# A change to a kernel

A Trainium2 kernel in raw Bass. Each change is traced through the code before it is run; then its result is given, and at the end why.

## The inputs

From the reference program:

~~~python
D_MODEL = 2048
BATCH = 1
SEQ = 256
DEPTH = 1
DEC_BATCH = 8
DEC_SEQ = 1
PAST_LEN = 1024
PAGE_SIZE = 128
N_META = 16
N_HEADS = 8
N_KV_HEADS = 2
HEAD_DIM = 128
ATTN_WIDTH = N_HEADS * HEAD_DIM
KV_WIDTH = N_KV_HEADS * HEAD_DIM
N_IDX_HEADS = 16
IDX_DIM = 64
TOPK_MAX = 256
POOL_WINDOWS = (2, 4, 8, 16)
POOL_WIDTH = D_MODEL - ATTN_WIDTH
POOL_GROUP = POOL_WIDTH // len(POOL_WINDOWS)
POOL_BUF = max(POOL_WINDOWS) - 1
MIX_WIDTH = ATTN_WIDTH + POOL_WIDTH
D_FF = 5632
CONV_WIDTH = 3
Q_BLOCK = 128
RMS_EPS = 1e-6
Q_END = ATTN_WIDTH
K_END = Q_END + KV_WIDTH
V_END = K_END + KV_WIDTH
IQ_END = V_END + N_IDX_HEADS * IDX_DIM
IK_END = IQ_END + IDX_DIM
IW_END = IK_END + N_IDX_HEADS
IN_COLS = IW_END + POOL_WIDTH
IN_OFFSETS = (Q_END, K_END, V_END, IQ_END, IK_END, IW_END)
kernel_name = "hymba_dsa_pool_convffn_step"
_drawn_inputs = setup_inputs
def setup_inputs(seed: int = 0) -> dict:
    key = jax.random.key(seed)
    ks = jax.random.split(key, 24)
    f32 = jnp.float32
    n_pages = PAST_LEN // PAGE_SIZE
    n_used = DEC_BATCH * n_pages
    n_pool = n_used + max(1, n_used // 4)
    nrm = lambda k, shape, s: jax.random.normal(k, shape, f32) * s
    page_table = jax.random.permutation(ks[0], n_pool)[:n_used].reshape(DEC_BATCH, n_pages).astype(jnp.int32)
    return {
        "x_prompt": nrm(ks[1], (BATCH, SEQ, D_MODEL), 1.0),
        "x_sample": nrm(ks[2], (DEC_BATCH, DEC_SEQ, D_MODEL), 1.0),
        "cache_k": nrm(ks[3], (DEPTH, n_pool, PAGE_SIZE, N_KV_HEADS, HEAD_DIM), 1.0),
        "cache_v": nrm(ks[4], (DEPTH, n_pool, PAGE_SIZE, N_KV_HEADS, HEAD_DIM), 1.0),
        "cache_kidx": nrm(ks[5], (DEPTH, n_pool, PAGE_SIZE, IDX_DIM), 1.0),
        "state_pool": nrm(ks[6], (DEPTH, DEC_BATCH, POOL_BUF, POOL_WIDTH), 1.0),
        "state_conv": nrm(ks[7], (DEPTH, DEC_BATCH, CONV_WIDTH - 1, 2 * D_FF), 1.0),
        "page_table": page_table,
        "meta_tokens": nrm(ks[8], (N_META, D_MODEL), 1.0),
        "w_in": nrm(ks[9], (DEPTH, D_MODEL, IN_COLS), D_MODEL ** -0.5),
        "w_o": nrm(ks[10], (DEPTH, MIX_WIDTH, D_MODEL), MIX_WIDTH ** -0.5),
        "pool_w": nrm(ks[11], (DEPTH, len(POOL_WINDOWS), POOL_GROUP, POOL_GROUP), POOL_GROUP ** -0.5),
        "pool_scale": 1.0 + nrm(ks[12], (DEPTH, POOL_WIDTH), 0.1),
        "g_mix_pre": 1.0 + nrm(ks[13], (DEPTH, D_MODEL), 0.02),
        "g_mix_post": 1.0 + nrm(ks[14], (DEPTH, D_MODEL), 0.02),
        "g_ffn_pre": 1.0 + nrm(ks[15], (DEPTH, D_MODEL), 0.02),
        "g_ffn_post": 1.0 + nrm(ks[16], (DEPTH, D_MODEL), 0.02),
        "w_up": nrm(ks[17], (DEPTH, D_MODEL, 2 * D_FF), D_MODEL ** -0.5),
        "conv_w": nrm(ks[18], (DEPTH, CONV_WIDTH, 2 * D_FF), CONV_WIDTH ** -0.5),
        "conv_b": nrm(ks[19], (DEPTH, 2 * D_FF), 0.01),
        "w_down": nrm(ks[20], (DEPTH, D_FF, D_MODEL), D_FF ** -0.5),
    }
def setup_inputs(seed=0):
    import zlib
    import numpy as np
    out = dict(_drawn_inputs(seed))
    spreads = {}
    factors = {'g_mix_post': 3.373, 'g_ffn_pre': 2.814, 'g_ffn_post': 4.982, 'conv_b': 6.811}
    for name, (base, spread) in spreads.items():
        noise = np.random.default_rng([zlib.crc32(name.encode()), seed]).standard_normal(out[name].shape)
        drawn = base * np.exp(spread * noise) if base else spread * noise
        out[name] = __import__('jax').numpy.asarray(drawn.astype(out[name].dtype))
    for name, factor in factors.items():
        out[name] = (out[name] * factor).astype(out[name].dtype)
    return out
~~~

## The kernel

This version passes the check below. Parts that the changes do not touch are left out, as marked.

~~~python
from contextlib import ExitStack
import concourse.bass as bass
from concourse import mybir
import numpy as np
F32 = mybir.dt.float32
F32R = mybir.dt.float32r
I32 = mybir.dt.int32
U32 = mybir.dt.uint32
ALU = mybir.AluOpType
ACT = mybir.ActivationFunctionType
AX = mybir.AxisListType
P = 128
D_MODEL, SEQ, DB, PAST, PAGE = 2048, 256, 8, 1024, 128
N_META, HEADS, KV, HD = 16, 8, 2, 128
IDX_HEADS, IDX_DIM = 16, 64
POOL_WIDTH, POOL_BUF, D_FF = 1024, 15, 5632
TOPK_MAX, EPS = 256, 1e-6
WINDOWS = (2, 4, 8, 16)
TP = N_META + SEQ
T = TP + DB
CONV = 3
L = N_META - (CONV - 1)
TU = T - L
TG = T - N_META
KM = D_MODEL // P
PAGES = PAST // PAGE
CTX = PAST + 1
TOPK_P = min(TOPK_MAX, TP // 4)
TOPK_S = min(TOPK_MAX, CTX // 4)
FT = D_FF // P
# ... lines 31 to 33 left out
SENT = -(-TOPK_P // 8) * 8 - TOPK_P
S_AT = [0, 128 + SENT, 384 + 2 * SENT]
S_W = 656 + 3 * SENT
A_AT = [0, 128, 384]
NEG = -3e38
BIG = 3e38
MASKED = -1e30
RING = 4
CW = 8 * P
C_IK = 0
C_IQ = C_IK + 2
C_PROJ = C_IQ + 16
C_WOP = C_PROJ + 40
C_WOA = C_WOP + 16
# ... lines 48 to 50 left out
T_IK, T_IQ = 0, 1
T_PROJ = T_IQ + 8
T_WOP = T_PROJ + 20
# ... lines 54 to 59 left out
CWT, CBT = 72, 72 + 3 * 2 * FT
PAR_W = CBT + 2 * FT
IDN, ONE, HREP, BLK, EXP8, M64, INV, DIX = 0, 128, 256, 384, 392, 456, 464, 528
CON_W = 529
# ... lines 64 to 82 left out
class Steps:
    def __init__(self, eng, sem):
        self.eng, self.sem, self.n, self.turn = eng, sem, 0, 0
    def then(self, ins):
        ins.then_inc(self.sem, 1)
        self.n += 1
    def wait(self):
        self.eng.wait_ge(self.sem, self.turn + self.n)
    def link(self, ins):
        self.then(ins)
        self.wait()
def build_program(nc, a):
    ctx = ExitStack()
    def sem(name):
        return ctx.enter_context(nc.semaphore(name))
# ... lines 98 to 102 left out
    par = sb("par", [P, PAR_W])
    con = sb("con", [P, CON_W])
# ... lines 105 to 110 left out
    h_hi = sb("h_hi", [P, KM, T], F32R, at_h)
    h_lo = sb("h_lo", [P, KM, T], F32R, at_h)
# ... lines 113 to 118 left out
    qbd = sb("qbd", [P, 2 * DB * 64], at=at_1)
    qnew = sb("qnew", [P, 2 * 64], at=at_1)
    kT = sb("kT", [P, KV, T], at=at_1)
    vT = sb("vT", [P, KV, T], at=at_1)
    vrow = sb("vrow", [P, 3, KV * HD], at=at_1)
    vnew = sb("vnew", [DB, KV * HD], at=at_1)
    ikT = sb("ikT", [IDX_DIM, T], at=at_1)
# ... lines 126 to 135 left out
    mxs = sb("mxs", [64, 5], at=at_1)
    dens = sb("dens", [64, 5], at=at_1)
    pnm = sb("pnm", [64, DB], at=at_1)
    pnew = sb("pnew", [DB, 64], at=at_1)
# ... lines 140 to 143 left out
    S = sb("S", [P, S_W], at=at_1)
    W = sb("W", [P, S_W], at=at_1)
    Ss = sb("Ss", [DB, CTX], at=at_1)
    Ws = sb("Ws", [DB, CTX], at=at_1)
    kidx = cache_ring[:, :].rearrange("p (b s) -> p b s", b=PAIRS)
    vring = cache_ring[:, :].rearrange("p (r g e) -> p r g e", r=2, g=PAGES)
    U = mixed[:, 0:8 * (POOL_BUF + T)].rearrange("p (j t) -> p j t", j=8)
    UW = POOL_BUF + TP
# ... lines 152 to 157 stand in the diff
    iqbd = short[:, 2432:2432 + PAIRS * P]
    relus = short[:, 2944:2944 + CTX]
    diff = short[:, 0:8 * T].rearrange("p (j t) -> p j t", j=8)
    prob = short[:, 0:1312].rearrange("p (r s) -> p r s", r=2)
    probT = short[:, 1312:1312 + 864].rearrange("p (r s) -> p r s", r=2)
    probs = short[0:64, 2176:2176 + CTX]
    outs = cst_free[0:HEADS, :].rearrange("h (b e) -> h b e", b=DB)
    probsT = short[:, 3204:3204 + 512].rearrange("p (g c) -> p g c", g=PAGES)
    x0 = part
    partf = part[:, :, :].rearrange("p k t -> p (k t)")
    poolw = partf[:, 0:2048].rearrange("p (g k d) -> p g k d", g=4, k=2)
# ... lines 169 to 174 left out
    cst = sb("cst", [P, 2, 2 * FT, DB], at=at_2)
# ... lines 176 to 184 left out
    bank = [ctx.enter_context(nc.psum_tensor(f"bank{i}", [P, 512], F32)) for i in range(8)]
# ... lines 186 to 196 left out
    tile_freed = sem("tile_freed")
    x_loaded = [sem(f"x_loaded{i}") for i in range(4)]
    par_loaded = sem("par_loaded")
    con_loaded = sem("con_loaded")
    s_loaded = sem("s_loaded")
    pt_loaded = sem("pt_loaded")
    poolw_loaded = sem("poolw_loaded")
    kix_ready = sem("kix_ready")
# ... lines 205 to 211 stand in the diff
    cst_loaded = sem("cst_loaded")
    stored = sem("stored")
    u_stored = sem("u_stored")
    copied = sem("copied")
    zeroed = sem("zeroed")
# ... lines 217 to 232 left out
    sidx_done = sem("sidx_done")
# ... lines 234 to 237 left out
    vrow_ready = sem("vrow_ready")
    diff_ready = sem("diff_ready")
    pmix_done = sem("pmix_done")
    pmix_hi = sem("pmix_hi")
    pmix_lo = sem("pmix_lo")
# ... lines 243 to 249 left out
    pv_done = sem("pv_done")
    o_hi = sem("o_hi")
    o_lo = sem("o_lo")
    kq_used = sem("kq_used")
    vq_used = sem("vq_used")
    smask_ready = sem("smask_ready")
    sscore_done = sem("sscore_done")
# ... lines 257 to 262 left out
    spv_done = sem("spv_done")
# ... lines 264 to 289 left out
    def hi_chunk(act_eng, r, cj, width=CW):
        s = cj % RING
        act_eng.wait_ge(raw_loaded[s], 16 * (r + cj // RING + 1))
        if cj >= RING:
            act_eng.wait_ge(chunk_used, 4 * r + cj - RING + 1)
        nc.scalar.activation(hi[:, s, 0:width], raw[:, s, 0:width], ACT.Copy).then_inc(hi_ready, 1)
    def lo_chunk(eng, ops, done, r, cj, width=CW):
# ... lines 297 to 305 left out
    with nc.Block() as block:
        @block.sync
        def _(sp):
            def load(r, cj, src, width=CW):
                if not isinstance(r, int):
                    lo_wait(sp, r - 1, cj) if cj >= C_UP else lo_wait(sp, r, cj - RING)
                elif 4 * r + cj >= RING:
                    lo_wait(sp, 0, 4 * r + cj - RING)
                sp.dma_start(raw[:, cj % RING, 0:width], src).then_inc(raw_loaded[cj % RING], 16)
            for j in range(2):
                load(0, C_IK + j, a["w_ik"][:, j * 8 * IKW:(j + 1) * 8 * IKW], 8 * IKW)
            def pages(n):
                page = sp.value_load(ptrow[0:1, bass.ds(n, 1)], min_val=0, max_val=a["cache_k"].shape[0] - 1)
                sp.dma_start(kscr[n], a["cache_k"][page]).then_inc(scr_loaded, 16)
                sp.dma_start(vscr[n], a["cache_v"][page]).then_inc(scr_loaded, 16)
            w_in = a["w_in"]
            def load_in(r, cj, t):
                for j in range(2):
                    load(r, cj + j, w_in[t, :, j * CW:(j + 1) * CW])
            load_in(0, C_IQ, 0)
            sp.wait_ge(pt_loaded, 48)
# ... lines 327 to 378 stand in the diff
            load_up(0)
            with sp.Fori(1, FT) as i:
                load_up(i)
            def load_down(i, t):
                for j in range(6):
                    c0, c1 = DOWN_CUT[j], DOWN_CUT[j + 1]
                    load(3 * i, C_DOWN + 6 * t + j, a["w_down"][2 * i + t, :, c0 * P:c1 * P], (c1 - c0) * P)
# ... lines 386 to 388 left out
            for k in range(0, KM, 2):
                in_pool = sum(n <= k + 1 for n in Y_POOL)
                sp.wait_ge(y_ready, k + 2 - in_pool)
                if in_pool:
                    sp.wait_ge(y_pool, in_pool)
                sp.dma_start(a["y"][:, k:k + 2, :], o2[:, k:k + 2, :]).then_inc(stored, 16)
            sp.wait_ge(stored, 16 * (4 + KM // 2))
            sp.wait_ge(u_stored, 16)
            sp.wait_ge(copied, 32)
        @block.gpsimd
        def _(pool):
            nc.gpsimd.memset(iqbd, 0.0).then_inc(zeroed, 1)
            nc.gpsimd.memset(qbd[:, :], 0.0).then_inc(zeroed, 1)
            nc.gpsimd.memset(qnew[:, :], 0.0).then_inc(zeroed, 1)
            nc.gpsimd.memset(U[:, :, 0:POOL_BUF], 0.0).then_inc(zeroed, 1)
            pool.wait_ge(kix_ready, 1)
            kidx_rows = a["cache_kidx"]
            for b in range(PAIRS):
                for g in range(PAGES):
                    n = b * PAGES + g
                    nc.gpsimd.indirect_dma_start(
                        kidx[:, b, g * PAGE:(g + 1) * PAGE], None, kidx_rows,
                        bass.IndirectOffsetOnAxis(ap=kix[:, n:n + 1], axis=0)).then_inc(kidx_loaded, 16)
            with pool.Fori(0, (C_UP - C_PROJ) // 4) as i:
                for j in range(4):
# ... lines 414 to 420 stand in the diff
            with pool.Fori(1, FT) as i:
                for j in (0, 2):
                    lo_chunk(pool, nc.gpsimd, lo_pool, i, C_UP + j)
            with pool.Fori(0, KM // 2) as i:
                for j in range(0, 12, 2):
                    lo_chunk(pool, nc.gpsimd, lo_pool, 3 * i, C_DOWN + j, down_width(C_DOWN + j))
            for k in Y_POOL:
                pool.wait_ge(o_scaled, KM + k + 1)
                nc.gpsimd.tensor_tensor(o2[:, k, :], x2[:, k, :], o2[:, k, :], ALU.add).then_inc(y_pool, 1)
        @block.scalar
        def _(act_eng):
            ae = act_eng
            st = Steps(ae, act_step)
            for n in range(4):
                ae.dma_start(x0[:, 4 * n:4 * n + 4, :], a["x"][:, 4 * n:4 * n + 4, :]).then_inc(x_loaded[n], 16)
                if n == 0:
                    ae.dma_start(par[:, :], a["par"]).then_inc(par_loaded, 16)
                    ae.dma_start(con[:, :], a["con"]).then_inc(con_loaded, 16)
                    ae.dma_start(ptab[0:64, :], a["pages_even"].broadcast_to([64, PAIRS * PAGES])).then_inc(pt_loaded, 16)
                    ae.dma_start(ptab[64:128, :], a["pages_odd"].broadcast_to([64, PAIRS * PAGES])).then_inc(pt_loaded, 16)
# ... lines 441 to 486 left out
            for h in range(12, 16):
                relu_head(h, h % 2)
                hi_chunk(ae, 0, C_PROJ + h - 12)
            ae.wait_ge(sidx_done, 1)
            nc.scalar.activation(relus[:, 0:512], bank[4][:, :], ACT.Relu, scale=IDX_SCALE).then_inc(srelu_done, 1)
# ... lines 492 to 515 stand in the diff
                ae.wait_ge(soft_in, h + 1)
                for n, (q0, nq, nk) in enumerate(QT):
# ... lines 518 to 550 stand in the diff
                if j >= 2:
                    ae.wait_ge(sq_used, KM + j - 2)
                nc.scalar.activation(sq[:, j % 2, L:], part[:, j, L:], ACT.Square).then_inc(sq_ready, 1)
            root(2, L)
            for k in range(KM):
                ae.wait_ge(xt_ready, k + 1)
                nc.scalar.activation(h_hi[:, k, L:], x1[:, k, L:], ACT.Copy,
                                     scale=par[:, G3 + k:G3 + k + 1]).then_inc(h_hi_ready, 1)
                ae.wait_ge(sq_used, 2 * KM + k - 2)
                nc.scalar.activation(sq[:, k % 2, L:], x1[:, k, L:], ACT.Square).then_inc(sq_ready, 1)
            ae.dma_start(xscr, x1[:, :, N_META:]).then_inc(x_spilled, 16)
            root(3, L)
            def conv_bias(r, p, v):
                f = 2 * r + v
                ae.wait_ge(up_ready, f + 1)
                nc.scalar.activation(act[:, v, :], up[:, p, v, CONV - 1:], ACT.Identity,
                                     scale=par[:, bass.ds(CWT + 4 * FT + f, 1)],
                                     bias=par[:, bass.ds(CBT + f, 1)]).then_inc(act_ready, 1)
# ... lines 569 to 611 left out
        def _(dve):
            st = Steps(dve, dve_step)
            mul = ALU.mult
# ... lines 615 to 653 left out
            def index_queries(t):
# ... lines 655 to 658 left out
                for e in range(2):
                    h = 2 * t + e
                    src = slice(64 * e, 64 * e + 64)
# ... lines 662 to 666 left out
                for e in range(2):
                    src = slice(64 * e, 64 * e + 64)
                    ins = nc.vector.tensor_tensor(iq[:, 2 * (t % 2) + e, :], ps[src, 0:T], rms[src, :], mul)
# ... lines 670 to 674 left out
            def index_sum(h):
                dve.wait_ge(relu_ready, h + 1)
                for n, (q0, nq, nk) in enumerate(QT):
                    acc = S[0:nq, S_AT[n]:S_AT[n] + nk]
                    ins = nc.vector.scalar_tensor_tensor(
# ... lines 680 to 696 left out
            def prompt_round(n):
                for q, (q0, nq, nk) in enumerate(QT):
                    src = (S if n == 0 else W)[0:nq, S_AT[q]:S_AT[q] + nk + SENT]
                    st.then(nc.vector.max(top8[0:nq, q, :], src))
                st.wait()
                for q, (q0, nq, nk) in enumerate(QT):
                    src = (S if n == 0 else W)[0:nq, S_AT[q]:S_AT[q] + nk + SENT]
                    st.then(nc.vector.match_replace(W[0:nq, S_AT[q]:S_AT[q] + nk + SENT], top8[0:nq, q, :], src, NEG))
                st.wait()
            def sample_round(n):
                src = (Ss if n == 0 else Ws)[:, :]
                st.link(nc.vector.max(top8s[:, :], src))
                st.link(nc.vector.match_replace(Ws[:, :], top8s[:, :], src, NEG))
# ... lines 710 to 713 left out
            ROUNDS_S = TOPK_S // 8
            rounds_s = iter(range(ROUNDS_S))
# ... lines 716 to 736 left out
            def pool_group(g):
                w = WINDOWS[g]
                u = U[:, 2 * g:2 * g + 2, :]
                src, step, n = u, 1, 0
                while step < w:
# ... lines 742 to 744 left out
                    src, step, n = dst, 2 * step, n + 1
# ... lines 746 to 757 left out
                nc.vector.scalar_tensor_tensor(d[:, :, TP:T], s, 1.0 / w, un, ALU.mult,
                                               ALU.subtract).then_inc(diff_ready, 1)
                dve.wait_ge(diff_ready, g + 1)
            dve.wait_ge(poolw_loaded, 32)
            for t in range(K0, K0 + 4):
                ps = tile_ready(t)
                dst = kT[:, t - K0, :] if t < V0 else vT[:, t - V0, :]
                ins = nc.vector.tensor_tensor(dst, ps[:, 0:T], rms[:, :], mul)
                ins.then_inc(tile_freed, 1)
                pool_group(t - K0)
            for t in range(Q0, Q0 + HEADS):
# ... lines 769 to 772 left out
                off = (h // 4) * 64 + h
                st.then(nc.vector.tensor_tensor(qbd[:, off:off + 136 * (DB - 1) + 1:136], ps[:, TP:T],
                                                rms[:, TP:T], mul))
                st.then(nc.vector.tensor_tensor(qnew[:, off:off + 8 * (DB - 1) + 1:8], ps[:, TP:T],
                                                rms[:, TP:T], mul))
# ... lines 778 to 784 stand in the diff
            SCALE = float(HD) ** -0.5
            def w_o_pool(j):
                dve.wait_ge(chunk_used, C_WOP + j + 1)
                nc.vector.tensor_copy(part[:, j, L:], bank[(T_WOP + j) % 2][:, L:T]).then_inc(tile_freed, 1)
            def masked_scores(h):
# ... lines 790 to 792 left out
                for n, (q0, nq, nk) in enumerate(QT):
                    src = bank[2][0:nq, A_AT[n]:A_AT[n] + nk] if n < 2 else bank[3][0:nq, 0:nk]
                    st.then(nc.vector.tensor_tensor_reduce(
                        prob[0:nq, h % 2, A_AT[n]:A_AT[n] + nk], src, W[0:nq, S_AT[n]:S_AT[n] + nk], 1.0, -BIG,
                        ALU.add, ALU.max, mx[0:nq, n:n + 1]))
# ... lines 798 to 803 stand in the diff
                dve.wait_ge(exp_done, 3 * h + 3)
                st.link(nc.vector.reciprocal(rden[:, :], den[:, :]))
                for n, (q0, nq, nk) in enumerate(QT):
# ... lines 807 to 857 stand in the diff
                dve.wait_ge(sq_used, n - 1)
            for j in range(KM):
                dve.wait_ge(chunk_used, C_WOA + j + 1)
                nc.vector.tensor_tensor(part[:, j, L:], bank[(T_WOA + j) % 2][:, L:T], part[:, j, L:],
# ... lines 862 to 867 stand in the diff
            add_squares(2 * KM, (KM - 1) % 2)
            inv_rms(2, L)
            def residual(o, k, g, first, done):
                nc.vector.scalar_tensor_tensor(o, o, par[:, g + k:g + k + 1], rms[:, first:],
                                               ALU.mult, ALU.mult).then_inc(done, 1)
            def stage_hi_lo(k):
                dve.wait_ge(h_hi_ready, KM + k + 1)
                nc.vector.scalar_tensor_tensor(h_lo[:, k, L:], x1[:, k, L:], par[:, G3 + k:G3 + k + 1],
                                               h_hi[:, k, L:].bitcast(F32), ALU.mult,
                                               ALU.subtract).then_inc(h_lo_ready, 1)
# ... lines 878 to 892 left out
            def conv_taps(r, v, p):
# ... lines 894 to 899 left out
                ins = nc.vector.tensor_tensor(act[:, v:v + 1, SEQ:], act[:, v:v + 1, SEQ:],
# ... lines 901 to 936 left out
            def down_out(i, t, r, tail=False, head=False):
# ... lines 938 to 943 left out
                nc.vector.tensor_copy(o2[:, bass.ds(n, 1), :],
                                      bank[(T_DOWN + t) % 2][:, N_META:T].unsqueeze(1)).then_inc(o_ready, 1)
                dve.wait_ge(sq_ready, 3 * KM + n + 1)
                nc.vector.tensor_tensor(sumsq[:, N_META:], sumsq[:, N_META:], sq[:, t, N_META:], ALU.add).then_inc(sq_used, 1)
# ... lines 948 to 954 left out
            for k in range(KM):
                residual(o2[:, k, :], k, G4, N_META, o_scaled)
                if k not in Y_POOL:
                    dve.wait_ge(o_scaled, KM + k + 1)
                    nc.vector.tensor_tensor(o2[:, k, :], x2[:, k, :], o2[:, k, :], ALU.add).then_inc(y_ready, 1)
# ... lines 960 to 971 stand in the diff
                        mm(out, w_hi, x_lo[:, k, first:], start=False, stop=False)
                        done += 1
                        last = mm(out, w_lo, x_hi[:, k, first:], start=False, stop=(done == total))
                    last.then_inc(chunk_used, 1)
            def tile_free(n):
                if isinstance(n, int) and n < 2:
                    return
                pe.wait_ge(tile_freed, n - 1)
            HALF = [list(range(8)), list(range(8, 16))]
            out = bank[0][0:IKW, 0:T]
            pe.wait_ge(con_loaded, 16)
            for k in range(KM):
# ... lines 984 to 990 left out
                last = mm(out, w_lo, h_hi[:, k, :], start=False, stop=(k == KM - 1))
# ... lines 992 to 1002 left out
            def index_scores(h, p, e):
                if not isinstance(h, int) or h >= 2:
                    pe.wait_ge(relu_ready, h - 1)
                for n, (q0, nq, nk) in enumerate(QT):
                    o = bank[2 + 2 * e][0:nq, A_AT[n]:A_AT[n] + nk] if n < 2 else bank[3 + 2 * e][0:nq, 0:nk]
                    last = mm(o, iq[:, 2 * p + e, q0:q0 + nq], ikT[:, 0:nk], start=True, stop=True)
# ... lines 1009 to 1036 left out
            pe.wait_ge(kidx_loaded, 16 * PAIRS * PAGES)
            for b in range(PAIRS):
# ... lines 1039 to 1042 left out
                last = mm(bank[6][:, 0:1], w, iknew[:, b:b + 1], start=f, stop=l)
            last.then_inc(sidx_done, 1)
            def proj_tile(r, t, n):
                if isinstance(n, int) and n < T_PROJ + 2:
                    pe.wait_ge(iq_ready, n - 2)
                else:
                    pe.wait_ge(tile_freed, n - T_PROJ)
                stream_tile(r, [C_PROJ + 2 * t, C_PROJ + 2 * t + 1], HALF, h_hi, h_lo,
                            bank[(T_PROJ + t) % 2][:, 0:T])
            proj_tile(0, 0, T_PROJ)
            pe.wait_ge(srelu_done, 3)
            mm(bank[2][0:DB, :], iwblk[:, :], relus[:, 0:512], start=True, stop=True)
# ... lines 1055 to 1061 stand in the diff
                nc.tensor.transpose(bank[6][:, g * 128:g * 128 + 128], vT[:, g, 0:128], ident)
                nc.tensor.transpose(bank[6][:, 256 + g * 128:384 + g * 128], vT[:, g, 128:256], ident)
# ... lines 1064 to 1083 stand in the diff
                g = h // (HEADS // KV)
                for n, (q0, nq, nk) in enumerate(QT):
# ... lines 1086 to 1095 stand in the diff
                tr = nc.tensor.transpose
                for n, (q0, nq, nk) in enumerate(QT):
                    tr(bank[4][:, q0:q0 + nq], prob[0:nq, p, A_AT[n]:A_AT[n] + 128], con[0:nq, IDN:IDN + nq])
                for n in (1, 2):
                    q0, nq, nk = QT[n]
                    tr(bank[4][:, TP + q0 - 128:TP + q0 - 128 + nq],
                       prob[0:nq, p, A_AT[n] + 128:A_AT[n] + 256], con[0:nq, IDN:IDN + nq])
                tr(bank[4][0:16, 416:432], prob[0:16, p, A_AT[2] + 256:A_AT[2] + 272],
# ... lines 1104 to 1152 stand in the diff
                    at = (2 * b + g) * HEADS
# ... lines 1154 to 1159 stand in the diff
                    pe.wait_ge(tile_freed, 36 + j)
                else:
                    pe.wait_ge(o_ready, j - 1)
                stream_tile(0, [C_WOA + j], [HALF[0]], h_hi, h_lo, bank[(T_WOA + j) % 2][:, L:T], L)
            def total(n, used, first):
                pe.wait_ge(sq_used, used)
                mm(misc[:, first:T], con[:, ONE:ONE + P], sumsq[:, first:], start=True, stop=True).then_inc(sum_ready, 1)
# ... lines 1167 to 1169 left out
            for k in range(KM):
# ... lines 1171 to 1177 left out
                last = mm(out, w_lo, h_hi[:, k, L:], start=False, stop=(k == KM - 1))
# ... lines 1179 to 1215 left out
def kernel(**inputs):
# ... lines 1217 to 1237 left out
    par = [features(f[n][0]) for n in ("g_mix_pre", "g_mix_post", "g_ffn_pre", "g_ffn_post", "pool_scale")]
    par += [features(pairs(f["conv_w"][0])[i]) for i in range(3)] + [features(pairs(f["conv_b"][0]))]
    con, causal = shape_constants()
    n_pool = f["cache_k"].shape[1]
    table = np.ascontiguousarray(f["page_table"]).astype(np.int32, copy=False)
    state_conv = features(pairs(f["state_conv"][0]))
# ... lines 1244 to 1272 left out
    y, k, v, u, ik = rows(o["y"]), rows(o["k"]), rows(o["v"]), rows(o["u"]), np.ascontiguousarray(o["ik"].T)
    last = rows(o["uplast"]).reshape(2 + DB, FT, 2, P).transpose(0, 2, 1, 3).reshape(2 + DB, 2 * D_FF)
# ... lines 1275 to 1283 left out
~~~

## The check

Each version is built for the chip and then run in the instruction-level simulator with its race detector on. The run must end, and the outputs must be finite and agree with the reference within bounds. A version can fail by a data race, a semaphore race, a deadlock, NaN or inf, wrong values, a read of memory that it has not written, or a refusal by the build. The simulator fills memory that was never written with NaN and refuses most reads of bytes that still belong to an earlier tile.

## Change 1, to the kernel above

~~~diff
--- before.py
+++ after.py
@@ -152,6 +152,8 @@
     at = 8 * (POOL_BUF + T)
     win = [mixed[:, at + n * 2 * UW:at + (n + 1) * 2 * UW].rearrange("p (j t) -> p j t", j=2) for n in range(3)]
     kring = mixed[:, 0:4096].rearrange("p (r g e) -> p r g e", r=2, g=PAGES)
+    def v_slot(b):
+        return vring[:, b % 2] if b % 4 < 2 else kring[:, b % 2]
     x1 = mixed[:, :].rearrange("p (k t) -> p k t", k=KM)
     iq = short[0:IDX_DIM, 0:4 * T].rearrange("p (h t) -> p h t", h=4)
     relu = short[:, 1120:1120 + 1312].rearrange("p (r s) -> p r s", r=2)
@@ -205,7 +207,7 @@
     kidx_loaded = sem("kidx_loaded")
     scr_loaded = sem("scr_loaded")
     k_loaded = [sem(f"k_loaded{i}") for i in range(2)]
-    v_loaded = [sem(f"v_loaded{i}") for i in range(2)]
+    v_loaded = [sem(f"v_loaded{i}") for i in range(4)]
     x1_loaded = sem("x1_loaded")
     x2_loaded = sem("x2_loaded")
     x_spilled = sem("x_spilled")
@@ -327,52 +329,71 @@
             with sp.Fori(0, 4) as i:
                 for t in (1, 2):
                     load_in(i, C_IQ + 2 * t, 2 * i + t)
-                    pages(4 * i + 2 * t - 2)
-                    pages(4 * i + 2 * t - 1)
+                    for n in range(2 * t - 2, 3 * t - 1):
+                        pages(5 * i + n)
             for t in (9, 10):
                 load_in(0, C_IQ + 2 * t, t)
-                pages(2 * t - 2)
-                pages(2 * t - 1)
+                pages(2 * t + 2)
+                pages(2 * t + 3)
             with sp.Fori(0, 8) as i:
                 for t in (11, 12):
                     load_in(i, C_IQ + 2 * t, 2 * i + t)
-                    pages(4 * i + 2 * t - 2)
-                    pages(4 * i + 2 * t - 1)
+                    for n in range(2 * t + 2, 3 * t - 8 + (t == 11)):
+                        pages(5 * i + n)
             load_in(0, C_IQ + 54, 27)
-            with sp.Fori(0, 4) as i:
-                for j in range(4):
-                    load(i, C_WOP + j, a["w_o"][4 * i + j, :, CW:2 * CW])
-                    if j < 3:
-                        pages(3 * i + 52 + j)
             kv_src = [[kscr, vscr][n].rearrange("(b g) p e -> b p g e", b=DB) for n in range(2)]
             def load_k(b):
                 if b >= 2:
                     sp.wait_ge(kq_used, b - 1)
                 sp.dma_start(kring[:, b % 2], kv_src[0][b]).then_inc(k_loaded[b % 2], 16)
             def load_v(b):
-                if b >= 2:
-                    sp.wait_ge(spv_done if b % 2 else vq_used, b // 2)
-                sp.dma_start(vring[:, b % 2], kv_src[1][b]).then_inc(v_loaded[b % 2], 16)
+                if b in (2, 3):
+                    sp.wait_ge(kq_used, DB - 3 + b)
+                if b >= 4:
+                    sp.wait_ge(spv_done if b % 2 else vq_used, b // 2 - 1)
+                sp.dma_start(v_slot(b), kv_src[1][b]).then_inc(v_loaded[b % 4], 16)
+            def load_wo(n):
+                j, half = n % KM, 1 - n // KM
+                load(0, C_WOP + n, a["w_o"][j, :, half * CW:(half + 1) * CW])
+            for n in range(4):
+                load_wo(n)
             sp.wait_ge(scr_loaded, 2 * DB * PAGES * 16)
+            sp.wait_ge(sidx_done, 1)
             sp.wait_ge(diff_ready, 4)
             sp.wait_ge(u_stored, 16)
-            sp.wait_ge(sidx_done, 1)
-            for b in range(2):
-                load_k(b)
-                load_v(b)
-            for j in range(4):
-                load(0, C_WOA + j, a["w_o"][j, :, 0:CW])
-            for b in range(2, DB):
-                load_k(b)
-            for b in range(2, DB):
-                load_v(b)
-            sp.wait_ge(kq_used, DB)
-            sp.dma_start(x1, a["x"]).then_inc(x1_loaded, 16)
+            load_k(0)
+            load_k(1)
+            for n in range(4, 8):
+                load_wo(n)
+            load_v(0)
+            load_v(1)
+            load_k(2)
+            for h in range(HEADS):
+                load_wo(8 + h)
+                if h + 3 < DB:
+                    load_k(h + 3)
+                elif h < 7:
+                    load_v(h - 3)
+            for n in range(16, 19):
+                load_wo(n)
+            load_v(4)
+            load_v(5)
+            load_wo(19)
+            load_v(6)
+            load_v(7)
+            load_wo(20)
+            load_wo(21)
+            sp.wait_ge(spv_done, 4)
+            for n in range(4):
+                sp.dma_start(x1[:, 4 * n:4 * n + 4, :], a["x"][:, 4 * n:4 * n + 4, :]).then_inc(x1_loaded, 16)
+                if n % 2:
+                    load_wo(22 + n // 2)
             sp.wait_ge(so_lo, 2)
-            sp.dma_start(cst[:, :, :, :], a["state_conv"]).then_inc(cst_loaded, 16)
-            with sp.Fori(0, 3) as i:
-                for j in range(4):
-                    load(i, C_WOA + 4 + j, a["w_o"][4 * i + 4 + j, :, 0:CW])
+            for n in range(2):
+                sp.dma_start(cst[:, n], a["state_conv"][:, n]).then_inc(cst_loaded, 16)
+                load_wo(24 + n)
+            for n in range(26, 32):
+                load_wo(n)
             def load_up(r):
                 for j in range(4):
                     load(r, C_UP + j, a["w_up"][2 * r + j // 2, :, (j % 2) * CW:(j % 2 + 1) * CW])
@@ -414,7 +435,7 @@
                     lo_chunk(pool, nc.gpsimd, lo_pool, i, C_PROJ + j)
             for j in (0, 2):
                 lo_chunk(pool, nc.gpsimd, lo_pool, 0, C_UP + j)
-            pool.wait_ge(x1_loaded, 16)
+            pool.wait_ge(x1_loaded, 64)
             for k in range(KM):
                 pool.wait_ge(o_scaled, k + 1)
                 nc.gpsimd.tensor_tensor(x1[:, k, L:], x1[:, k, L:], part[:, k, L:], ALU.add).then_inc(xt_ready, 1)
@@ -492,24 +513,27 @@
             nc.scalar.activation(relus[:, 512:1024], bank[5][:, :], ACT.Relu, scale=IDX_SCALE).then_inc(srelu_done, 1)
             nc.scalar.activation(relus[:, 1024:1025], bank[6][:, 0:1], ACT.Relu,
                                  scale=IDX_SCALE).then_inc(srelu_done, 1)
-            with ae.Fori(0, 9) as i:
+            with ae.Fori(0, 7) as i:
                 for j in range(4):
                     hi_chunk(ae, i, C_PROJ + 4 + j)
-            for j in range(4):
-                hi_chunk(ae, 0, C_WOP + j)
+            ae.wait_ge(diff_ready, 4)
+            ae.dma_start(a["u"], U[:, :, POOL_BUF:POOL_BUF + T]).then_inc(u_stored, 16)
+            ae.dma_start(a["k"], kT[:, :, :]).then_inc(stored, 16)
+            ae.dma_start(a["v"], vT[:, :, :]).then_inc(stored, 16)
+            ae.dma_start(a["ik"], ikT[:, :]).then_inc(stored, 16)
+            with ae.Fori(7, 9) as i:
+                for j in range(4):
+                    hi_chunk(ae, i, C_PROJ + 4 + j)
             ae.wait_ge(vt_done, 1)
             nc.scalar.activation(vrow[:, 0, :], bank[6][:, 0:256], ACT.Copy).then_inc(vrow_ready, 1)
             nc.scalar.activation(vrow[:, 1, :], bank[6][:, 256:512], ACT.Copy).then_inc(vrow_ready, 1)
             nc.scalar.activation(vrow[0:16, 2, :], misc[0:16, 0:256], ACT.Copy).then_inc(vrow_ready, 1)
             nc.scalar.activation(vnew[:, :], misc[0:DB, 256:512], ACT.Copy).then_inc(vrow_ready, 1)
-            ae.wait_ge(diff_ready, 4)
-            ae.dma_start(a["u"], U[:, :, POOL_BUF:POOL_BUF + T]).then_inc(u_stored, 16)
-            ae.dma_start(a["k"], kT[:, :, :]).then_inc(stored, 16)
-            ae.dma_start(a["v"], vT[:, :, :]).then_inc(stored, 16)
-            ae.dma_start(a["ik"], ikT[:, :]).then_inc(stored, 16)
+            for j in range(4):
+                hi_chunk(ae, 0, C_WOP + j)
             for j in range(8):
                 ae.wait_ge(pmix_done, j + 1)
-                nc.scalar.activation(h_hi[:, HEADS + j, L:], bank[2 + j % 2][:, L:T], ACT.Copy,
+                nc.scalar.activation(h_hi[:, HEADS + j, L:], bank[2 + j % 4][:, L:T], ACT.Copy,
                                      scale=par[:, PSC + j:PSC + j + 1]).then_inc(pmix_hi, 1)
             SCALE = float(HD) ** -0.5
             def exp_head(h):
@@ -518,33 +542,41 @@
                     sl = prob[0:nq, h % 2, A_AT[n]:A_AT[n] + nk]
                     nc.scalar.activation(sl, sl, ACT.Exp, scale=SCALE, bias=nmx[0:nq, n:n + 1],
                                          accum_out=den[0:nq, n:n + 1]).then_inc(exp_done, 1)
+            def head_out(h):
+                ae.wait_ge(pv_done, h + 1)
+                nc.scalar.activation(h_hi[:, h, L:TP], bank[5][:, L:TP], ACT.Copy).then_inc(o_hi, 1)
             exp_head(0)
             for h in range(HEADS):
                 p = h % 2
-                hi_chunk(ae, 0, C_WOP + 4 + 2 * h)
+                hi_chunk(ae, 0, C_WOP + 4 + h)
                 ae.wait_ge(probT_done, h + 1)
                 nc.scalar.activation(probT[:, p, 0:416], bank[4][:, 0:416], ACT.Copy).then_inc(probT_ready, 1)
                 nc.scalar.activation(probT[0:16, p, 416:432], bank[4][0:16, 416:432], ACT.Copy).then_inc(probT_ready, 1)
                 if h + 1 < HEADS:
                     exp_head(h + 1)
-                hi_chunk(ae, 0, C_WOP + 5 + 2 * h)
-                ae.wait_ge(pv_done, h + 1)
-                nc.scalar.activation(h_hi[:, h, L:TP], bank[5][:, L:TP], ACT.Copy).then_inc(o_hi, 1)
+                    head_out(h)
             ae.wait_ge(ssoft_in, 1)
             for n, (c0, c1) in enumerate(((0, 512), (512, 1024), (1024, 1025))):
-                src = bank[2 + n][0:64, :] if n < 2 else mxs[:, 2:3]
+                src = bank[6 + n][0:64, :] if n < 2 else mxs[:, 2:3]
                 nc.scalar.activation(probs[:, c0:c1], src, ACT.Exp, scale=SCALE,
                                      bias=mxs[:, 4:5], accum_out=dens[:, n:n + 1]).then_inc(sexp_done, 1)
+            head_out(HEADS - 1)
+            hi_chunk(ae, 0, C_WOP + 12)
+            hi_chunk(ae, 0, C_WOP + 13)
             ae.wait_ge(sprobT_done, 1)
             nc.scalar.activation(probsT[:, :, :], bank[4][:, :].rearrange("p (g c) -> p g c", g=PAGES),
                                  ACT.Copy).then_inc(sprobT_act, 1)
+            hi_chunk(ae, 0, C_WOP + 14)
             for n in range(2):
                 ae.wait_ge(spv_done, 2 * n + 1)
                 nc.scalar.activation(outs[:, 4 * n:4 * n + 2, :], bank[2 + n][0:HEADS, :].rearrange(
                     "h (b e) -> h b e", b=2), ACT.Copy).then_inc(outs_act, 1)
+                hi_chunk(ae, 0, C_WOP + 15 + 2 * n)
+                hi_chunk(ae, 0, C_WOP + 16 + 2 * n)
             ae.wait_ge(outT_done, 1)
             for g in range(KV):
                 nc.scalar.activation(h_hi[:, 4 * g:4 * g + 4, TP:T], out_by_head(g), ACT.Copy).then_inc(so_hi, 1)
+            hi_chunk(ae, 0, C_WOA + 3)
             for j in range(KM):
                 hi_chunk(ae, 0, C_WOA + 4 + j)
                 ae.wait_ge(o_ready, j + 1)
@@ -778,7 +810,7 @@
                 nc.vector.tensor_tensor(qT[:, h, 0:TP], ps[:, 0:TP], rms[:, 0:TP], mul).then_inc(tile_freed, 1)
             for j in range(8):
                 dve.wait_ge(pmix_hi, j + 1)
-                nc.vector.scalar_tensor_tensor(h_lo[:, HEADS + j, L:], bank[2 + j % 2][:, L:T],
+                nc.vector.scalar_tensor_tensor(h_lo[:, HEADS + j, L:], bank[2 + j % 4][:, L:T],
                                                par[:, PSC + j:PSC + j + 1], h_hi[:, HEADS + j, L:].bitcast(F32),
                                                ALU.mult, ALU.subtract).then_inc(pmix_lo, 1)
             dve.wait_ge(pmix_lo, 8)
@@ -798,6 +830,10 @@
                 st.wait()
                 st.then(nc.vector.tensor_scalar(nmx[:, 0:2], mx[:, 0:2], -SCALE, None, ALU.mult))
                 nc.vector.tensor_scalar(nmx[0:16, 2:3], mx[0:16, 2:3], -SCALE, None, ALU.mult).then_inc(soft_in, 1)
+            def head_low(h):
+                dve.wait_ge(o_hi, h + 1)
+                nc.vector.tensor_tensor(h_lo[:, h, L:TP], bank[5][:, L:TP], h_hi[:, h, L:TP].bitcast(F32),
+                                        ALU.subtract).then_inc(o_lo, 1)
             masked_scores(0)
             for h in range(HEADS):
                 p = h % 2
@@ -807,51 +843,58 @@
                     sl = prob[0:nq, p, A_AT[n]:A_AT[n] + nk]
                     nc.vector.tensor_scalar(sl, sl, rden[0:nq, n:n + 1], None, ALU.mult).then_inc(prob_ready, 1)
                 dve.wait_ge(prob_ready, 3 * h + 3)
-                w_o_pool(2 * h)
+                w_o_pool(h)
                 if h + 1 < HEADS:
                     masked_scores(h + 1)
-                for n in (0, 1):
-                    left = next(rounds_s, None)
-                    if left is not None:
-                        sample_round(left)
-                w_o_pool(2 * h + 1)
-                dve.wait_ge(o_hi, h + 1)
-                nc.vector.tensor_tensor(h_lo[:, h, L:TP], bank[5][:, L:TP], h_hi[:, h, L:TP].bitcast(F32),
-                                        ALU.subtract).then_inc(o_lo, 1)
+                    for n in range(2 if h < 4 else 1):
+                        left = next(rounds_s, None)
+                        if left is not None:
+                            sample_round(left)
+                    if h == HEADS - 2:
+                        st.link(nc.vector.tensor_tensor(Ws[:, :], Ss[:, :], Ws[:, :], ALU.not_equal))
+                        nc.vector.tensor_scalar(Ws[:, :], Ws[:, :], -1.0, -MASKED, ALU.add,
+                                                ALU.mult).then_inc(smask_ready, 1)
+                    head_low(h)
             assert next(rounds_s, None) is None
-            st.link(nc.vector.tensor_tensor(Ws[:, :], Ss[:, :], Ws[:, :], ALU.not_equal))
-            nc.vector.tensor_scalar(Ws[:, :], Ws[:, :], -1.0, -MASKED, ALU.add, ALU.mult).then_inc(smask_ready, 1)
             dve.wait_ge(sscore_done, 1)
-            st.then(nc.vector.reduce_max(mxs[:, 0:1], bank[2][0:64, :], AX.X))
-            st.then(nc.vector.reduce_max(mxs[:, 1:2], bank[3][0:64, :], AX.X))
-            st.link(nc.vector.tensor_tensor(pnm[:, :], bank[6][0:64, 0:DB], con[0:64, M64:M64 + DB], mul))
+            st.then(nc.vector.reduce_max(mxs[:, 0:1], bank[6][0:64, :], AX.X))
+            st.then(nc.vector.reduce_max(mxs[:, 1:2], bank[7][0:64, :], AX.X))
+            st.link(nc.vector.tensor_tensor(pnm[:, :], bank[2][0:64, 0:DB], con[0:64, M64:M64 + DB], mul))
             st.link(nc.vector.reduce_sum(mxs[:, 2:3], pnm[:, :], AX.X))
-            st.link(nc.vector.tensor_tensor(mxs[:, 2:3], mxs[:, 2:3], bank[6][0:64, DB:DB + 1], ALU.add))
+            st.link(nc.vector.tensor_tensor(mxs[:, 2:3], mxs[:, 2:3], bank[2][0:64, DB:DB + 1], ALU.add))
             st.link(nc.vector.reduce_max(mxs[:, 3:4], mxs[:, 0:3], AX.X))
             nc.vector.tensor_scalar(mxs[:, 4:5], mxs[:, 3:4], -SCALE, None, ALU.mult).then_inc(ssoft_in, 1)
+            w_o_pool(8)
             dve.wait_ge(sexp_done, 3)
             st.link(nc.vector.reduce_sum(dens[:, 3:4], dens[:, 0:3], AX.X))
             st.link(nc.vector.reciprocal(dens[:, 4:5], dens[:, 3:4]))
             st.link(nc.vector.tensor_scalar(probs, probs, dens[:, 4:5], None, ALU.mult))
             nc.vector.tensor_scalar(pnm[:, :], con[0:64, M64:M64 + DB], probs[:, 1024:1025], None,
                                     ALU.mult).then_inc(sprob_ready, 1)
+            head_low(HEADS - 1)
+            w_o_pool(9)
             dve.wait_ge(sprobT_done, 1)
             nc.vector.tensor_copy(pnew[:, :], bank[5][0:DB, 0:64]).then_inc(sprobT_dve, 1)
+            w_o_pool(10)
             for n in range(2):
+                w_o_pool(11 + 2 * n)
                 dve.wait_ge(spv_done, 2 * n + 2)
                 nc.vector.tensor_copy(outs[:, 4 * n + 2:4 * n + 4, :], bank[6 + n][0:HEADS, :].rearrange(
                     "h (b e) -> h b e", b=2)).then_inc(outs_dve, 1)
+                w_o_pool(12 + 2 * n)
             dve.wait_ge(so_hi, KV)
             for g in range(KV):
                 nc.vector.tensor_tensor(h_lo[:, 4 * g:4 * g + 4, TP:T], out_by_head(g),
                                         h_hi[:, 4 * g:4 * g + 4, TP:T].bitcast(F32),
                                         ALU.subtract).then_inc(so_lo, 1)
-            dve.wait_ge(cst_loaded, 16)
-            for i in range(2):
-                wi = par[:, CWT + i * 2 * FT:CWT + (i + 1) * 2 * FT].unsqueeze(2).broadcast_to([P, 2 * FT, DB])
-                st.link(nc.vector.tensor_tensor(cst[:, i], cst[:, i], wi, mul))
-            st.link(nc.vector.tensor_tensor(cst[:, 0], cst[:, 0], cst[:, 1], ALU.add))
+            w_o_pool(15)
             st.link(nc.vector.memset(sumsq[:, :], 0.0))
+            def conv_state():
+                dve.wait_ge(cst_loaded, 32)
+                for i in range(2):
+                    wi = par[:, CWT + i * 2 * FT:CWT + (i + 1) * 2 * FT].unsqueeze(2).broadcast_to([P, 2 * FT, DB])
+                    st.link(nc.vector.tensor_tensor(cst[:, i], cst[:, i], wi, mul))
+                st.link(nc.vector.tensor_tensor(cst[:, 0], cst[:, 0], cst[:, 1], ALU.add))
             def add_squares(n, slot):
                 dve.wait_ge(sq_ready, n)
                 nc.vector.tensor_tensor(sumsq[:, L:], sumsq[:, L:], sq[:, slot, L:], ALU.add).then_inc(sq_used, 1)
@@ -862,6 +905,8 @@
                                         ALU.add).then_inc(o_ready, 1)
                 if j:
                     add_squares(KM + j, (j - 1) % 2)
+                if j == 10:
+                    conv_state()
                 if j in (13, 15):
                     lo_chunk(dve, nc.vector, lo_dve, 0, C_UP + j - 12)
             dve.wait_ge(o_ready, KM)
@@ -960,12 +1005,14 @@
         @block.tensor
         def _(pe):
             mm = nc.tensor.matmul
-            def stream_tile(r, cjs, kts, x_hi, x_lo, out, first=0):
+            def stream_tile(r, cjs, kts, x_hi, x_lo, out, first=0, ready=None):
                 total, done = sum(len(k) for k in kts), 0
                 for cj, ks in zip(cjs, kts):
                     lo_wait(pe, r, cj)
                     s = cj % RING
                     for i, k in enumerate(ks):
+                        if ready:
+                            pe.wait_ge(ready, done + 1)
                         w_hi = hi[:, s, i * P:(i + 1) * P]
                         w_lo = lo[:, s, i * P:(i + 1) * P]
                         mm(out, w_hi, x_hi[:, k, first:], start=(done == 0), stop=False)
@@ -1055,7 +1102,7 @@
             mm(bank[3][0:DB, :], iwblk[:, :], relus[:, 512:1024], start=True, stop=True)
             mm(misc[0:DB, 0:1], iwblk[:, :], relus[:, 1024:1025], start=True, stop=True).then_inc(ssum_done, 1)
             proj_tile(0, 1, T_PROJ + 1)
-            with pe.Fori(0, 9) as i:
+            with pe.Fori(0, 8) as i:
                 proj_tile(i, 2, 2 * i + T_PROJ + 2)
                 proj_tile(i, 3, 2 * i + T_PROJ + 3)
             for g in range(KV):
@@ -1064,20 +1111,20 @@
                 nc.tensor.transpose(misc[0:16, g * 128:g * 128 + 128], vT[:, g, 256:272], ident)
                 last = nc.tensor.transpose(misc[0:DB, 256 + g * 128:384 + g * 128], vT[:, g, TP:T], ident)
             last.then_inc(vt_done, 1)
+            proj_tile(0, 18, T_PROJ + 18)
+            proj_tile(0, 19, T_PROJ + 19)
             pe.wait_ge(diff_ready, 4)
             for j in range(8):
                 g = j // 2
-                if j >= 2:
-                    pe.wait_ge(pmix_lo, j - 1)
+                if j >= 4:
+                    pe.wait_ge(pmix_lo, j - 3)
                 for k in range(2):
-                    last = mm(bank[2 + j % 2][:, L:T], poolw[:, g, k, (j % 2) * P:(j % 2 + 1) * P],
+                    last = mm(bank[2 + j % 4][:, L:T], poolw[:, g, k, (j % 2) * P:(j % 2 + 1) * P],
                               diff[:, 2 * g + k, L:], start=(k == 0), stop=(k == 1))
                 last.then_inc(pmix_done, 1)
-            def w_o_tile(c, j, half, n):
-                pe.wait_ge(tile_freed, n)
-                stream_tile(0, [c + j], [HALF[half]], h_hi, h_lo, bank[(T_WOP + j) % 2][:, L:T], L)
-            pe.wait_ge(tile_freed, 21)
-            pe.wait_ge(pmix_lo, 8)
+            def w_o_tile(j, ready=None):
+                pe.wait_ge(tile_freed, 20 + j)
+                stream_tile(0, [C_WOP + j], [HALF[1]], h_hi, h_lo, bank[(T_WOP + j) % 2][:, L:T], L, ready)
             def attention_scores(h):
                 if h:
                     pe.wait_ge(soft_in, h)
@@ -1086,10 +1133,41 @@
                     o = bank[2][0:nq, A_AT[n]:A_AT[n] + nk] if n < 2 else bank[3][0:nq, 0:nk]
                     last = mm(o, qT[:, h, q0:q0 + nq], kT[:, g, 0:nk], start=True, stop=True)
                 last.then_inc(score_done, 1)
+            def sample_scores(b):
+                pe.wait_ge(k_loaded[b % 2], 16 * (b // 2 + 1))
+                for g in range(KV):
+                    w = qbd[:, (2 * b + g) * 64:(2 * b + g) * 64 + 64]
+                    f = b == 0 and g == 0
+                    for c in range(2):
+                        last = mm(bank[6 + c][0:64, :], w,
+                                  kring[:, b % 2, 4 * c:4 * c + 4, g * PAGE:(g + 1) * PAGE], start=f, stop=False)
+                last.then_inc(kq_used, 1)
+            def sample_mask():
+                for g in range(KV):
+                    mm(bank[2][0:64, 0:DB], qnew[:, 64 * g:64 * g + 64], kT[:, g, TP:T], start=(g == 0), stop=(g == 1))
+                pe.wait_ge(smask_ready, 1)
+                e8 = con[0:DB, EXP8:EXP8 + 64]
+                mm(bank[6][0:64, :], e8, Ws[:, 0:512], start=False, stop=True)
+                mm(bank[7][0:64, :], e8, Ws[:, 512:1024], start=False, stop=True)
+                mm(bank[2][0:64, DB:DB + 1], e8, Ws[:, 1024:1025], start=True, stop=True).then_inc(sscore_done, 1)
+            def sample_values(b):
+                pe.wait_ge(v_loaded[b % 4], 16 * (b // 4 + 1))
+                o = bank[(2, 6, 3, 7)[b // 2]][0:HEADS, (b % 2) * 256:(b % 2) * 256 + 256]
+                cols = slice(HEADS * b, HEADS * b + HEADS)
+                mm(o, pnew[:, cols], vnew[:, :], start=True, stop=False)
+                for n in range(PAGES):
+                    last = mm(o, probsT[:, n, cols], v_slot(b)[:, n, :], start=False, stop=(n == PAGES - 1))
+                last.then_inc(vq_used if b % 2 == 0 else spv_done, 1)
+            pe.wait_ge(tile_freed, 21)
+            pe.wait_ge(pmix_lo, 6)
             attention_scores(0)
+            w_o_tile(0, pmix_lo)
+            pe.wait_ge(vrow_ready, 4)
+            sample_scores(0)
             for h in range(HEADS):
                 p, g = h % 2, h // (HEADS // KV)
-                w_o_tile(C_WOP, 2 * h, 1, 20 + 2 * h)
+                if h:
+                    w_o_tile(h)
                 pe.wait_ge(prob_ready, 3 * h + 3)
                 if h:
                     pe.wait_ge(probT_ready, 2 * h)
@@ -1104,49 +1182,32 @@
                    con[0:16, IDN:IDN + 16]).then_inc(probT_done, 1)
                 if h + 1 < HEADS:
                     attention_scores(h + 1)
-                w_o_tile(C_WOP, 2 * h + 1, 1, 21 + 2 * h)
+                    sample_scores(h + 1)
+                else:
+                    sample_mask()
+                    w_o_tile(8)
                 pe.wait_ge(probT_ready, 2 * h + 2)
                 if h:
                     pe.wait_ge(o_lo, h)
-                else:
-                    pe.wait_ge(vrow_ready, 4)
                 vg = slice(g * HD, (g + 1) * HD)
                 mm(bank[5][:, L:TP], vrow[:, 0, vg], probT[:, p, L:TP], start=True, stop=False)
                 mm(bank[5][:, 128:TP], vrow[:, 1, vg], probT[:, p, TP:TP + 144], start=False, stop=False)
                 mm(bank[5][:, 256:TP], vrow[0:16, 2, vg], probT[0:16, p, 416:432], start=False,
                    stop=True).then_inc(pv_done, 1)
-            for g in range(KV):
-                mm(bank[6][0:64, 0:DB], qnew[:, 64 * g:64 * g + 64], kT[:, g, TP:T], start=(g == 0), stop=(g == 1))
-            for b in range(DB):
-                pe.wait_ge(k_loaded[b % 2], 16 * (b // 2 + 1))
-                for g in range(KV):
-                    w = qbd[:, (2 * b + g) * 64:(2 * b + g) * 64 + 64]
-                    f = b == 0 and g == 0
-                    for c in range(2):
-                        last = mm(bank[2 + c][0:64, :], w,
-                                  kring[:, b % 2, 4 * c:4 * c + 4, g * PAGE:(g + 1) * PAGE], start=f, stop=False)
-                last.then_inc(kq_used, 1)
-            pe.wait_ge(smask_ready, 1)
-            e8 = con[0:DB, EXP8:EXP8 + 64]
-            mm(bank[2][0:64, :], e8, Ws[:, 0:512], start=False, stop=True)
-            mm(bank[3][0:64, :], e8, Ws[:, 512:1024], start=False, stop=True)
-            mm(bank[6][0:64, DB:DB + 1], e8, Ws[:, 1024:1025], start=True, stop=True).then_inc(sscore_done, 1)
+            w_o_tile(9)
             pe.wait_ge(sprob_ready, 1)
             for g in range(PAGES):
                 nc.tensor.transpose(bank[4][:, 64 * g:64 * g + 64], probs[:, g * 128:g * 128 + 128],
                                     con[0:64, IDN:IDN + 64])
             pe.wait_ge(o_lo, HEADS)
             nc.tensor.transpose(bank[5][0:DB, 0:64], pnm[:, :], con[0:64, IDN:IDN + 64]).then_inc(sprobT_done, 1)
+            w_o_tile(10)
             pe.wait_ge(sprobT_act, 1)
             pe.wait_ge(sprobT_dve, 1)
-            for b in range(DB):
-                pe.wait_ge(v_loaded[b % 2], 16 * (b // 2 + 1))
-                o = bank[(2, 6, 3, 7)[b // 2]][0:HEADS, (b % 2) * 256:(b % 2) * 256 + 256]
-                cols = slice(HEADS * b, HEADS * b + HEADS)
-                mm(o, pnew[:, cols], vnew[:, :], start=True, stop=False)
-                for n in range(PAGES):
-                    last = mm(o, probsT[:, n, cols], vring[:, b % 2, n, :], start=False, stop=(n == PAGES - 1))
-                last.then_inc(vq_used if b % 2 == 0 else spv_done, 1)
+            for n in range(4):
+                sample_values(2 * n)
+                sample_values(2 * n + 1)
+                w_o_tile(11 + n)
             for b in range(DB):
                 pe.wait_ge(outs_act if b % 4 < 2 else outs_dve, b // 4 + 1)
                 for g in range(KV):
@@ -1154,6 +1215,7 @@
                     last = nc.tensor.transpose(bank[4][:, at:at + HEADS], outs[:, b, g * HD:(g + 1) * HD],
                                                con[0:HEADS, IDN:IDN + HEADS])
             last.then_inc(outT_done, 1)
+            w_o_tile(15)
             pe.wait_ge(so_lo, 2)
             for j in range(KM):
                 if j < 2:
~~~

### Trace

1. The hunks, in order.
- `v_slot(b)`: V for b%4<2 goes to `vring[:, b%2]`, otherwise to `kring[:, b%2]` (inside `mixed`).
- `v_loaded` grows from 2 to 4 semaphores.
- SP: new `pages` indices; `load_wo(n)` covers chunks C_WOP..C_WOP+31, interleaved with `load_k` and `load_v`; x1 is split into 4 DMAs behind `spv_done`, cst into 2.
- Pool: `x1_loaded` wait becomes 64.
- ACT: the stores of u, k, v, ik move ahead of the last 8 projection chunks; vrow copies move; pmix uses bank[2+j%4]; `head_out`; sample exp reads bank[6], bank[7].
- ACT: `hi_chunk` for w_o chunks is respread.
- DVE: pmix banks %4; `head_low`; rounds 2/1 per head; the mask is built at h=6; sample banks swapped (6, 7, 2); `w_o_pool` respread; `conv_state` at j=10.
- PE: `ready` in `stream_tile`; V transposes ahead of tiles 18 and 19; pmix wait `j-3`; `sample_scores`, `sample_mask`, `sample_values` interleaved with `w_o_tile`.

2. Pages. First loop: t=1 gives range(0,2), t=2 gives range(2,5), so 5i+0..4 covers 0..19. Then 20..23. Second loop: t=11 gives range(24,26), t=12 gives range(26,28): four offsets per trip, with stride 5. Checking the bound for t=11 again: 3·11−8+1=26, so n=24,25. For t=12: 2·12+2=26 and 3·12−8+0=28, so n=26,27. Trip i issues pages 5i+24..5i+27.

3. Running that loop: i=0 gives 24..27, i=1 gives 29..32, i=3 gives 39..42, i=7 gives 59..62. Pages 28, 33, 38, 43, 48, 53, 58, 63 are never issued. The old block `pages(3 * i + 52 + j)` is removed and no other `pages` call is added. The total is 20+4+32=56 calls. Checking against the passing code: 16+4+32+12=64=DB·PAGES, so the old count matches the constant and the new one falls 8 short.

4. Does the wait survive that count? `pages` holds two DMAs, each `.then_inc(scr_loaded, 16)`, so `scr_loaded` ends at 56·32=1792. The kept line is `sp.wait_ge(scr_loaded, 2 * DB * PAGES * 16)`, that is 2·8·8·16=2048. The SP text from line 306 to 378 is fully printed or stands in the diff, and `pages` is its only incrementer there. The printed lines of the other engines never name `scr_loaded`, and in the passing code the 64 calls alone give 2048, an exact fit. The first loop is recounted as well: t=1 has 2t−2=0, 3t−1=2; t=2 has 2, 5: five per trip, 20 in all. The second loop has 4 per trip where its stride asks for 5. SP stops at this wait 256 short.

5. What is issued before that wait? All `load_in` tiles up to t=27 and `load_wo(0..3)`, chunks C_WOP+0..3. Behind it stand `load_k(0)`, `load_k(1)`, `load_wo(4..)`. On PE, `sample_scores(0)` waits `k_loaded[0] >= 16`, never raised. ACT in head 0 stops in `hi_chunk(ae, 0, C_WOP + 4)` on `raw_loaded[s]`. DVE needs `probT`-dependent and `chunk_used` signals that never come. All engines stop. What remains is whether any other fault lies in code that runs before this point.

6. Page bounds and the unwritten scratch rows: the highest index is 62, inside the 64 rows of `kscr`. The missing rows would be read by `load_k` through `kv_src`, first row 28 in b=3, but that DMA stands behind the unmet wait and is never issued.

7. Moved stores on ACT. Chunks: before the stores ACT has done C_PROJ+0..3 and Fori(0,7) gives +4..+31, tiles 0..15; Fori(7,9) gives +32..+39. `ae.wait_ge(diff_ready, 4)` needs the four `pool_group` calls, made in the loop `range(K0, K0 + 4)`, followed by `range(Q0, Q0 + HEADS)`. With 20 tiles, 8 for U and 8 for Q, the printed order puts K and V ahead of the Q tiles, hence inside tiles 0..15; the values of K0 and V0 are left out. Is the write of `vT[:, 1]` complete? It is `ins.then_inc(tile_freed, 1)`, followed on DVE by `pool_group(3)`, whose last instruction raises `diff_ready` to 4; the same wait guarded these stores before, now without the preceding `vt_done` wait. The inner waits of `pool_group` are left out, so this is not decided; the Trainium skill, "PSUM — Partial Sum Buffer", states that the VectorE queue is strict FIFO.

8. V transposes into bank[6] and `misc`, now after tile 17. `proj_tile` for n=T_PROJ+17 waits `tile_freed >= 17`, which covers the V tiles under the order of step 7. The earlier reader of bank[6] is the third relu, closed by `pe.wait_ge(srelu_done, 3)`. ACT reads after `ae.wait_ge(vt_done, 1)`. Tile numbering: Fori(0,8) ends at tiles 16, 17 and the two explicit calls give 18, 19.

9. pmix over banks 2..5. j=0..3 write banks 2,3,4,5 without a `pmix_lo` wait; j=4 rewrites bank 2 after `pmix_lo >= 1`, j=7 rewrites bank 5 after `pmix_lo >= 4`, the DVE read of j=3, itself after `pmix_hi >= 4`. Banks 4 and 5 were last read by the sample relus, covered by `srelu_done >= 3`. `h_hi[:, 8+j]` is overwritten by ACT after `pmix_done`, raised by a matmul issued after tile 19; the Trainium skill, "TensorE: Matmul & The Clock Gate", states that matmuls finish in program order.

10. `attention_scores(0)` writes banks 2 and 3 after `pmix_lo >= 6`: their last users are j=4 and j=5, counts 5 and 6. `w_o_tile(0, pmix_lo)` waits `pmix_lo >= done+1` for k=8..15, counts 1..8, matching `h_lo[:, 8+j]`; `tile_freed >= 21` already stands above it. `pe.wait_ge(vrow_ready, 4)` frees bank[6] and `misc` before `sample_scores(0)`, which then stops on `k_loaded[0]` without issuing a matmul.

11. Places after the stop, briefly. `hi_chunk` calls: 0..3, 4..11, 12, 13, 14, 15, 16, 17, 18, then C_WOA+3=19, in sequence. `load_v(2)` waits `kq_used >= 7` for K slot 0 (last read b=6), `load_v(3)` waits 8. `load_v(4)` waits `vq_used >= 1`, `load_v(7)` waits `spv_done >= 2` (b=3). x1 overlays `kring` after `spv_done >= 4`. Rounds in the head loop number 2·4+3=11; the rounds consumed earlier are left out, so the `assert next(rounds_s, None) is None` is not decided; the old loop offered up to 16 slots with a None test. No new operand puts GpSimd or DMA on PSUM.

12. Weighing. The shortfall of `scr_loaded`, 1792 against 2048, follows from printed lines alone and holds on every schedule. The read of unwritten scratch rows lies behind it. The round-count assert and the ordering of the moved `vT` store depend on omitted lines and show no fault in what is printed. The forecast is a hang at `sp.wait_ge(scr_loaded, 2 * DB * PAGES * 16)`, with PE stuck on `k_loaded[0]`.

Verdict before the run: it deadlocks (chance of passing: 2 in 100).

### Result

The version deadlocked.

~~~text
DeadlockException: Deadlock detected!
simulate(): machine quiescent with 52 timeline(s) still parked — deadlock:
  core 0 I-1337: parked on SemWait { wait: SyncWait { sync_type: semaphore, id: 102, ant_name: Some("raw_loaded2"), wait_mode: sem_ge_imm, wait_value: Some(256), wait_reg: None }, receive_overhead_ns: 4 }
  core 0 I-2579: parked on SemWait { wait: SyncWait { sync_type: semaphore, id: 162, ant_name: Some("score_done"), wait_mode: sem_ge_imm, wait_value: Some(2), wait_reg: None }, receive_overhead_ns: 7 }
  core 0 I-4336: parked on SemWait { wait: SyncWait { sync_type: semaphore, id: 121, ant_name: Some("k_loaded0"), wait_mode: sem_ge_imm, wait_value: Some(16), wait_reg: None }, receive_overhead_ns: 29 }
[cut]
~~~

## Trying a fix

Steps 3 and 4 found it: 56 `pages` calls leave `scr_loaded` at 1792 of 2048. The cut message fits step 5: `k_loaded0` at 16 is PE in `sample_scores(0)`, `raw_loaded2` at 256 is chunk `C_WOP + 4`, `score_done` at 2 is DVE. The second loop must issue five pages per trip.

~~~diff
--- before.py
+++ after.py
@@ -339,5 +339,5 @@
                 for t in (11, 12):
                     load_in(i, C_IQ + 2 * t, 2 * i + t)
-                    for n in range(2 * t + 2, 3 * t - 8 + (t == 11)):
+                    for n in range(2 * t + 2, 3 * t - 7):
                         pages(5 * i + n)
             load_in(0, C_IQ + 54, 27)
~~~

For t=11 the range stays 24, 25; for t=12 it becomes 26, 27, 28. Eight trips of stride 5 then cover pages 24 to 63 once each, and 20+4+40 calls give `scr_loaded` exactly 2048. The highest index is 63, inside the table. The risk is the interleaving of K, V and w_o loads that the stop hid; its printed waits recount without a cycle, and the round assert held in the build. Chance of passing: 90 in 100.

The patched version passed the check.

The run confirms the count: with 64 `pages` calls the unchanged `scr_loaded` wait is met, and the reordered K, V and w_o loads behind it end without a deadlock or a reported race. The patch cures the fault, adds no order and gives up no part of the change. That the wait for `score_done` is on DVE was a guess at left-out lines of `masked_scores`. The patched version was not run on a chip.

## Why change 1 failed

The rule comes from the code: `sp.wait_ge(scr_loaded, 2 * DB * PAGES * 16)` is met only when every one of the 64 pages has been copied, since each `pages` call adds 32. Before the change, four loops and blocks of calls together issued exactly 64, the last twelve of them in the loop over `C_WOP` that the change removes. The version before the repair would hang on a chip too (not run): the code leaves the wait unsatisfiable on any schedule.

The trace in hindsight. Steps 2 to 4 decided it, and their counts hold.

Step 5 is false on DVE: "needs `probT`-dependent and `chunk_used` signals that never come". `w_o_pool(0)` needs `chunk_used` 59, which `w_o_tile(0, pmix_lo)` raises before `sample_scores(0)`. DVE goes on to `masked_scores(1)`, where it likely waits in left-out lines for the scores of head 1, which PE issues only after `sample_scores(0)`.

Steps 7 and 8 rested on left-out `K0`, `V0` and `pool_group` lines, step 11 on left-out earlier rounds. The build reached the simulator, so the round-count assert holds. The patched version keeps the moved `vT` store and the simulator accepts it. The unwritten scratch rows of step 6 are gone in the patched version, which fills all 64.

To carry over. When DMA calls that feed a counting semaphore are redistributed over loops, list the indices each `range` yields per trip, compare their number with the loop's stride, and compare the total of increments with the constant in the unchanged wait.
